# A change to a kernel

A Trainium2 kernel in Tile. Each change is traced through the code before it is run; then its result is given, and at the end why.

## The inputs

From the reference program:

~~~python
D_MODEL = 2048
BATCH = 1
SEQ = 256
DEPTH = 1
MLSTM_HEADS = 8
MLSTM_QK_DIM = 128
MLSTM_V_DIM = 256
MLSTM_QK_WIDTH = MLSTM_HEADS * MLSTM_QK_DIM
MLSTM_V_WIDTH = MLSTM_HEADS * MLSTM_V_DIM
CHUNK = 64
CONV_WIDTH = D_MODEL
CONV_GROUPS = 16
CONV_K = 3
EPS = 1e-6
SPLIT_WIDTHS = (
    MLSTM_QK_WIDTH, MLSTM_QK_WIDTH,
    MLSTM_V_WIDTH, MLSTM_V_WIDTH, MLSTM_V_WIDTH,
    MLSTM_HEADS, MLSTM_HEADS,
    CONV_WIDTH, CONV_WIDTH, CONV_WIDTH, CONV_WIDTH,
    D_MODEL, D_MODEL,
)
IN_WIDTH = sum(SPLIT_WIDTHS)
kernel_name = "hybrid_mlstm_shortconv_gated_block"
_drawn_inputs = setup_inputs
def setup_inputs(seed: int = 0) -> dict:
    key = jax.random.key(seed)
    ks = jax.random.split(key, 16)
    d = D_MODEL
    nrm = jax.random.normal
    x = nrm(ks[0], (BATCH, SEQ, d), jnp.float32)
    c = nrm(ks[1], (BATCH, d), jnp.float32)
    norm1_w = 1.0 + 0.05 * nrm(ks[2], (DEPTH, d), jnp.float32)
    w_ada = 0.3 * d ** -0.5 * nrm(ks[3], (DEPTH, d, 3 * d), jnp.float32)
    b_ada = 0.02 * nrm(ks[4], (DEPTH, 3 * d), jnp.float32)
    w_in = d ** -0.5 * nrm(ks[5], (DEPTH, d, IN_WIDTH), jnp.float32)
    b_in = 0.02 * nrm(ks[6], (DEPTH, IN_WIDTH), jnp.float32)
    offs = _split_offsets()
    f_off = offs[6]
    b_in = b_in.at[:, f_off:f_off + MLSTM_HEADS].add(jnp.linspace(3.0, 6.0, MLSTM_HEADS, dtype=jnp.float32))
    conv_w = CONV_K ** -0.5 * nrm(ks[7], (DEPTH, CONV_K, CONV_WIDTH), jnp.float32)
    headnorm_w = 1.0 + 0.05 * nrm(ks[8], (DEPTH, MLSTM_V_WIDTH), jnp.float32)
    w_proj_a = MLSTM_V_WIDTH ** -0.5 * nrm(ks[9], (DEPTH, MLSTM_V_WIDTH, d), jnp.float32)
    w_proj_b = CONV_WIDTH ** -0.5 * nrm(ks[10], (DEPTH, CONV_WIDTH, d), jnp.float32)
    w_out = d ** -0.5 * nrm(ks[11], (DEPTH, d, d), jnp.float32)
    normf_w = 1.0 + 0.05 * nrm(ks[12], (d,), jnp.float32)
    return {"x": x, "c": c, "norm1_w": norm1_w, "w_ada": w_ada, "b_ada": b_ada,
            "w_in": w_in, "b_in": b_in, "conv_w": conv_w, "headnorm_w": headnorm_w,
            "w_proj_a": w_proj_a, "w_proj_b": w_proj_b, "w_out": w_out, "normf_w": normf_w}
def setup_inputs(seed=0):
    import zlib
    import numpy as np
    out = dict(_drawn_inputs(seed))
    spreads = {}
    factors = {'norm1_w': 5.51, 'b_ada': 4.959, 'headnorm_w': 200.0}
    for name, (base, spread) in spreads.items():
        noise = np.random.default_rng([zlib.crc32(name.encode()), seed]).standard_normal(out[name].shape)
        drawn = base * np.exp(spread * noise) if base else spread * noise
        out[name] = __import__('jax').numpy.asarray(drawn.astype(out[name].dtype))
    for name, factor in factors.items():
        out[name] = (out[name] * factor).astype(out[name].dtype)
    return out
~~~

## The kernel

This version passes the check below.

~~~python
from collections import deque
from contextlib import ExitStack
import concourse.bass as bass
import concourse.tile as tile
from concourse import mybir
from concourse._compat import with_exitstack
F32 = mybir.dt.float32
F32R = mybir.dt.float32r
AF = mybir.ActivationFunctionType
ALU = mybir.AluOpType
PSUM = bass.MemoryType.PSUM
S, D, NH, DK, DV = 256, 2048, 8, 128, 256
EPS = 1e-6
VW = DV + 2
OFF = {"qk": 0, "v": 2048, "o": 4096, "z": 6144, "if": 8192, "u": 8208, "B": 10256, "C": 12304,
       "zb": 14352, "gA": 16400, "gB": 18448}
COLS = ["n1", "b_shift", "b_scale", "b_gate", "qk", "gA", "gB", "u", "B", "C", "zb", "cw0", "cw1", "cw2"]
COL = {n: 16 * i for i, n in enumerate(COLS)}
NCOL = 16 * len(COLS) + 1
ROWS = ["c", "v", "o", "z", "hn", "nf"]
SEGMENTS = [("qk", 0, 2), ("v", 0, 2), ("o", 0, 5), ("z", 0, 8), ("gA", 0, 10),
            ("qk", 2, 16), ("z", 8, 16), ("o", 5, 16), ("v", 2, 16), ("gA", 10, 16)]
ADA = (-2.5, 0.8, 0.45)
FEATURE = ("qk", "gA")
KEEP = 4
WARM = (7, 0, 4, 3, 5)
TAIL = ((0, 512), (1024, 512), (512, 256), (1536, 256), (768, 256), (1792, 256))
def units():
    for grp, k0, k1 in SEGMENTS:
        for k in range(k0, k1):
            for half in range(2):
                yield ("outer", grp, k, half)
    for i in range(2):
        yield ("if", "if", i, 0)
    for j in range(4):
        for i in range(8):
            yield ("inner", "gB", j, i)
    for j in range(4):
        for grp in ("u", "C", "B", "zb"):
            for i in range(8):
                yield ("inner", grp, j, i)
    for j in range(4):
        for grp in ("yA", "yB"):
            for i in range(8):
                yield ("inner", grp, j, i)
    for k in range(16):
        for half in range(2):
            yield ("out", "out", k, half)
UNITS = list(units())
@with_exitstack
def body(ctx: ExitStack, tc: tile.TileContext, wu, wa, xT_d, x_d, cols_d, rows_d, out_d):
    nc = tc.nc
    act, dve, pool, pe, sync = nc.scalar, nc.vector, nc.gpsimd, nc.tensor, nc.sync
    slots = ctx.enter_context(tc.tile_pool(name="slots", bufs=1))
    wp = ctx.enter_context(tc.tile_pool(name="wp", bufs=1))
    ps = ctx.enter_context(tc.tile_pool(name="ps", bufs=2, space=PSUM))
    dram = ctx.enter_context(tc.tile_pool(name="dram", bufs=1, space=bass.MemoryType.DRAM))
    ctx.enter_context(tc.manual_schedule())
    RAW, AB, HL, HD = 6, 4, 3, 2
    def slot(tag, shape, name, dt=F32):
        return slots.tile(shape, dt, name=name, tag=tag)
    def psum(tag, name):
        return ps.tile([128, 2, 512], F32, name=name, tag=tag)
    def bcast_row(name, lo=0, n=D):
        return bass.AP(tensor=rows_d.tensor, offset=rows_d.offset + ROWS.index(name) * D + lo, ap=[[0, 128], [1, n]])
    cols = slot("cols", [128, NCOL], "cols")
    ident = slot("ident", [128, 128], "ident")
    ones = slot("ones", [128, 128], "ones")
    eps_c = slot("eps", [128, 1], "eps_c")
    dummy = slot("dummy", [128, 1], "dummy")
    def col(name, i, n=1):
        return cols[:, COL[name] + i:COL[name] + i + n]
    c_b = slot("cb", [128, D], "c_b")
    xT = slot("s2", [128, 16, S], "xT")
    c_row = slot("s3", [128, D], "c_row")
    dve.memset(c_row[:, 0:1024], 0.0)
    pool.memset(c_row[:, 1024:2048], 0.0)
    dve.memset(ones, 1.0)
    dve.memset(dummy, 1.0)
    dve.memset(eps_c, EPS)
    for i in range(4):
        sync.dma_start(xT[:, 4 * i:4 * i + 4, :], xT_d[:, 4 * i:4 * i + 4, :])
        if i == 0:
            sync.dma_start(c_row[0:1, :], rows_d[ROWS.index("c"):ROWS.index("c") + 1, :])
    sync.dma_start(cols, cols_d)
    pool.affine_select(ident, ones, pattern=[[-1, 128]], compare_op=ALU.is_equal, fill=0.0, base=0,
                       channel_multiplier=1)
    identr = slot("identr", [NH, NH], "identr", F32R)
    act.activation(identr, ident[0:NH, 0:NH], AF.Copy)
    NU = len(UNITS)
    pieces = [(part, k, half) for k in range(16) for part in (1, 0) for half in range(2)]
    pieces += [(2, k, half) for k in range(16) for half in range(2)]
    stream = []
    at = [0.0] * 4
    for n in range(4, len(pieces)):
        at.append(ADA[0] if n == 4 else at[-1] + 1.0 / ADA[1 if pieces[n][0] < 2 else 2])
    nxt = 0
    for u in range(NU):
        v = max(u - HD, 0)
        need = 4 * (UNITS[v][2] + 1) if UNITS[v][0] == "outer" else 64
        while nxt < len(pieces) and (at[nxt] <= u or nxt < need):
            stream.append(("a", nxt))
            nxt += 1
        stream.append(("w", u))
    raw, head, rest, ada = {}, {}, {}, {}
    state = {"issued": 0, "done": 0, "w": 0, "a": 0}
    def issue():
        while state["issued"] < len(stream):
            what, n = stream[state["issued"]]
            if what == "w":
                if n >= state["w"] + RAW:
                    return
                raw[n] = wp.tile([128, 1024], F32, name=f"raw{n}", tag="raw", bufs=RAW)
                sync.dma_start(raw[n], wu[n])
            else:
                if n >= state["a"] + AB:
                    return
                ada[n] = wp.tile([128, 1024], F32, name=f"ada{n}", tag="ada", bufs=AB)
                part, k, half = pieces[n]
                sync.dma_start(ada[n], wa[part, k, half])
            state["issued"] += 1
    issue()
    act.activation(dummy, dummy, AF.Silu)
    warm = psum("a", "warm")
    def keep_warm(n):
        for _ in range(n):
            pe.matmul(warm[:, 0, 0:128], lhsT=ones, rhs=ones, start=True, stop=True)
    keep_warm(WARM[0])
    cps = []
    for i in range(2):
        cp = psum("g", f"c{i}")
        cps.append(cp)
        for b in range(2):
            lo = 1024 * i + 512 * b
            pe.matmul(cp[:, b, :], lhsT=ones, rhs=c_row[:, lo:lo + 512], start=True, stop=True)
    keep_warm(WARM[1])
    ssq = psum("a", "ssq")
    sqs = []
    def silu_c(j):
        act.activation(c_b[:, 1024 * j:1024 * j + 1024], cps[j].rearrange("p a n -> p (a n)"), AF.Silu)
    for i in range(4):
        sq = slot(f"s{4 + i}", [128, 4, S], f"sq{i}")
        sqs.append(sq)
        act.activation(sq, xT[:, 4 * i:4 * i + 4, :], AF.Square)
        if i % 2 == 1:
            pool.tensor_tensor(sq, sq, sqs[i - 1], op=ALU.add)
            for b in range(4):
                for t in range(2):
                    pe.matmul(ssq[:, t, 0:128], lhsT=sq[:, b, 128 * t:128 * t + 128], rhs=ones,
                              start=(i == 1 and b == 0), stop=(i == 3 and b == 3))
            keep_warm(WARM[2] if i == 1 else 0)
    silu_c(0)
    silu_c(1)
    act.activation(dummy, ones[:, 0:1], AF.Sqrt)
    rs = slot("rs", [128, 2, 1], "rs")
    rstd_b = wp.tile([128, S], F32, name="rstd_b", tag="drest", bufs=2)
    rb = psum("g", "rb")
    act.activation(rs, ssq[:, :, 0:1], AF.Sqrt, bias=eps_c, scale=1.0 / D)
    keep_warm(WARM[3])
    act.activation(dummy, warm[:, 0, 0:1], AF.Copy)
    def x_norm():
        dve.reciprocal(rs, rs)
        for t in range(2):
            dg = wp.tile([128, 128], F32, name=f"dg{t}", tag="dmat", bufs=2)
            act.activation(dg, ident, AF.Copy, scale=rs[:, t, :])
            pe.matmul(rb[:, 0, 128 * t:128 * t + 128], lhsT=ones, rhs=dg, start=(t == 0), stop=(t == 1),
                      skip_group_check=True)
        keep_warm(WARM[4])
        act.activation(rstd_b, rb[:, 0, 0:S], AF.Copy)
    bs1 = slot("bs1", [128, 16], "bs1")
    dve.tensor_scalar(bs1, cols[:, COL["b_scale"]:COL["b_scale"] + 16], 1.0, None, op0=ALU.add)
    hH = slot("s0", [128, 16, S], "hH", F32R)
    hL = slot("s1", [128, 16, S], "hL", F32R)
    acc = slot("acc", [128, 3, 16, 2], "acc")
    ab = slot("ab", [128, 2, 16], "ab")
    gate = slot("gate", [128, 16], "gate")
    def ada_piece(n):
        part, k, half = pieces[n]
        t = ada.pop(n)
        dve.scalar_tensor_tensor(t, t, 1.0, c_b[:, half * 1024:half * 1024 + 1024], op0=ALU.mult, op1=ALU.mult,
                                 accum_out=acc[:, part, k, half:half + 1])
        if n == 2:
            x_norm()
        if part == 0 and half == 1:
            a, b = ab[:, 0, k:k + 1], ab[:, 1, k:k + 1]
            dve.scalar_tensor_tensor(a, acc[:, 1, k, 0:1], bs1[:, k:k + 1], acc[:, 1, k, 1:2], op0=ALU.add, op1=ALU.add)
            dve.tensor_tensor(a, a, col("n1", k), op=ALU.mult)
            dve.scalar_tensor_tensor(b, acc[:, 0, k, 0:1], col("b_shift", k), acc[:, 0, k, 1:2], op0=ALU.add, op1=ALU.add)
            if k == 0:
                dve.tensor_tensor(xT[:, 0, :], xT[:, 0, :], rb[:, 0, 0:S], op=ALU.mult)
            if k < 15:
                pool.tensor_tensor(xT[:, k + 1, :], xT[:, k + 1, :], rstd_b, op=ALU.mult)
            act.activation(hH[:, k, :], xT[:, k, :], AF.Identity, bias=b, scale=a)
            hk = wp.tile([128, S], F32, name=f"h{k}", tag="dmat", bufs=2)
            act.activation(hk, xT[:, k, :], AF.Identity, bias=b, scale=a)
            if k == 0:
                split_head(0)
            dve.tensor_tensor(hL[:, k, :], hk, hH[:, k, :].bitcast(F32), op=ALU.subtract)
        if n == len(pieces) - 1:
            dve.tensor_tensor(gate, acc[:, 2, :, 0], acc[:, 2, :, 1], op=ALU.add)
            dve.tensor_tensor(gate, gate, cols[:, COL["b_gate"]:COL["b_gate"] + 16], op=ALU.add)
    keepH, keepL = {}, {}
    def split_head(n):
        head[n] = wp.tile([128, 1024], F32R, name=f"wh{n}", tag="wh", bufs=HL)
        dve.tensor_copy(head[n], raw[n])
    def split(n):
        kind, grp, k, half = UNITS[n]
        if kind == "out" and k >= 16 - KEEP:
            i = (k - (16 - KEEP)) * 2 + half
            head[n], rest[n] = keepH[i], keepL[i]
        else:
            if n:
                head[n] = wp.tile([128, 1024], F32R, name=f"wh{n}", tag="wh", bufs=HL)
            if kind != "if":
                rest[n] = wp.tile([128, 1024], F32R, name=f"wl{n}", tag="wl", bufs=HL)
        r = raw.pop(n)
        if n:
            act.activation(head[n], r, AF.Copy)
        if kind == "if":
            hv = head[n].rearrange("p (k c) -> p k c", k=8)[:, :, 64:128]
            rv = r.rearrange("p (k c) -> p k c", k=8)[:, :, 64:128]
            dve.tensor_tensor(hv, rv, hv.bitcast(F32), op=ALU.subtract)
            return
        dve.tensor_tensor(rest[n], r, head[n].bitcast(F32), op=ALU.subtract)
    def advance(upto):
        while state["done"] < len(stream):
            what, n = stream[state["done"]]
            if what == "w":
                if n > upto:
                    return
                split(n)
                state["w"] = n + 1
            else:
                ada_piece(n)
                state["a"] = n + 1
            state["done"] += 1
            issue()
    def mm_feature(tiles, w, j, sH, sL, k, first, last):
        wH, wL = w
        nb = 4 * len(tiles)
        def block(x):
            return x[k // 4][:, k % 4, :] if isinstance(x, list) else x[:, k, :]
        passes = ((wH, sH, first, False), (wH, sL, False, False), (wL, sH, False, last))
        for w, h, st, en in passes:
            for b in range(nb):
                o = tiles[b // 4].rearrange("p a (b n) -> p (a b) n", b=2)[:, b % 4, :]
                pe.matmul(o, lhsT=w[:, j + 128 * b:j + 128 * b + 128], rhs=block(h), start=st and b % 2 == 0,
                          stop=en and b % 2 == 1, skip_group_check=True)
    def mm_token(o, w, c0, aH, aL, k, t, first, last, banks=(0, 1)):
        wH, wL = w
        ts = slice(128 * t, 128 * t + 128)
        for a, ww, st, en in ((aH, wH, first, False), (aH, wL, False, False), (aL, wH, False, last)):
            for b in banks:
                pe.matmul(o[:, b, :], lhsT=a[:, k, ts], rhs=ww[:, c0 + 512 * b:c0 + 512 * b + 512], start=st, stop=en,
                          skip_group_check=True)
    ml = {}
    fillers = deque()
    later = deque()
    def run_fillers(n):
        for _ in range(min(n, len(fillers) + len(later))):
            (fillers or later).popleft()()
    dest = {}
    visits = {}
    def outer_begin(grp):
        if grp not in dest:
            tag = {"qk": "s3", "v": "s4", "o": "s5", "z": "s6", "gA": "s7"}[grp]
            if grp == "v":
                dest[grp] = slot(tag, [128, 2, NH, VW], "v_ext")
                dve.memset(dest[grp][:, :, :, DV:DV + 1], 1.0)
                dve.memset(dest[grp][:, :, :, DV + 1:VW], 0.0)
            elif grp in FEATURE:
                dest[grp] = slot(tag, [128, 16, S], grp)
            else:
                dest[grp] = slot(tag, [128, 2, D], grp)
        visits[grp] = visits.get(grp, 0) + 1
    def outer_evac(grp, half, tiles):
        d = dest[grp]
        for i, p in enumerate(tiles):
            if grp in FEATURE:
                b0 = half * 8 + 4 * i
                pv = p.rearrange("p a (b n) -> p (a b) n", b=2)
                if visits[grp] == 1:
                    act.activation(d[:, b0:b0 + 4, :], pv, AF.Copy)
                else:
                    dve.tensor_tensor(d[:, b0:b0 + 4, :], pv, d[:, b0:b0 + 4, :], op=ALU.add)
            else:
                if grp == "v":
                    dd = d[:, i, 4 * half:4 * half + 4, :DV]
                    pv = p.rearrange("p a (b n) -> p (a b) n", b=2)
                else:
                    dd = d[:, i, half * 1024:half * 1024 + 1024]
                    pv = p.rearrange("p a n -> p (a n)")
                if visits[grp] == 1:
                    act.activation(dd, pv, AF.Copy)
                else:
                    dve.tensor_tensor(dd, pv, dd, op=ALU.add)
    row_tiles = {}
    def row_load(row):
        def go():
            for half in range(2):
                bc = wp.tile([128, 1024], F32, name=f"{row}_{half}", tag="bc", bufs=2)
                sync.dma_start(bc, bcast_row(row, half * 1024, 1024))
                row_tiles[row, half] = bc
        return go
    def row_op(grp, row, op):
        d = dest[grp]
        def part(half, i):
            def go():
                bc = row_tiles[row, half]
                if grp == "v":
                    dd, bb = d[:, i, 4 * half:4 * half + 4, :DV], bc.rearrange("p (h n) -> p h n", h=4)
                else:
                    dd, bb = d[:, i, half * 1024:half * 1024 + 1024], bc
                dve.tensor_tensor(dd, dd, bb, op=op)
            return go
        return [part(half, i) for half in range(2) for i in range(2)]
    def activate(d, func):
        def part(i):
            return lambda: act.activation(d[:, i], d[:, i], func)
        return [part(i) for i in range(d.shape[1])]
    def idle():
        pass
    def outer_after(grp, last_visit):
        if not last_visit:
            return
        d = dest[grp]
        if grp in FEATURE:
            def biased(b):
                def go():
                    for i in (b, b + 1):
                        act.activation(d[:, i, :], d[:, i, :], AF.Sigmoid if grp == "gA" else AF.Identity, bias=col(grp, i))
                return go
            if grp == "qk":
                fillers.append(row_load("z"))
            (later if grp == "gA" else fillers).extend([biased(b) for b in range(0, 16, 2)])
            return
        parts = row_op(grp, grp, ALU.add)
        if grp == "v":
            vL = {}
            vH = slot("s2", [128, 2, NH, VW], "vH", F32R)
            ml["v"] = vH, vL
            def v_split(t, half):
                hs = slice(4 * half, 4 * half + 4)
                def go():
                    act.activation(vH[:, t, hs, :], d[:, t, hs, :], AF.Copy)
                    vL[t, half] = wp.tile([128, 4, VW], F32R, name=f"vL{t}{half}", tag="ada", bufs=AB)
                    dve.tensor_tensor(vL[t, half], d[:, t, hs, :], vH[:, t, hs, :].bitcast(F32), op=ALU.subtract)
                return go
            splits = [v_split(t, half) for half in range(2) for t in range(2)]
            fillers.extend(parts[:2] + [idle] + parts[2:] + [idle] + splits)
        elif grp == "o":
            for f in parts:
                fillers.extend([f, idle])
            fillers.append(row_load("v"))
            fillers.extend(activate(d.rearrange("p t (a n) -> p (t a) n", a=2), AF.Sigmoid))
        elif grp == "z":
            for f in parts:
                fillers.extend([f, idle])
            fillers.append(row_load("hn"))
            fillers.extend(activate(d.rearrange("p t (a n) -> p (t a) n", a=2), AF.Silu))
            for f in row_op("z", "hn", ALU.mult):
                fillers.extend([f, idle])
            fillers.append(row_load("o"))
    def gates_rows(pif):
        R = slot("cb", [NH, 8, S], "gate_rows")
        ml["R"] = R
        def row(i):
            def go():
                lo = 32 * i
                act.activation(R[:, i, :], pif[lo:lo + NH, 0, :S], AF.Identity, bias=cols[lo:lo + NH, NCOL - 1:NCOL])
                act.activation(R[:, 2 + i, :], pif[64 + lo:64 + lo + NH, 0, :S], AF.Copy)
                dve.tensor_tensor(R[:, i, :], R[:, i, :], R[:, 2 + i, :], op=ALU.add)
            return go
        fillers.extendleft([row(0), row(1)])
    def gates_math():
        R = ml["R"]
        r = [R[:, i, :] for i in range(8)]
        def one():
            dve.tensor_scalar(r[2], r[1], -1.0, None, op0=ALU.mult)
            dve.tensor_tensor(r[3], r[1], r[2], op=ALU.max)
            act.activation(r[3], r[3], AF.Exp, scale=-1.0)
        def two():
            dve.tensor_scalar(r[4], r[3], 1.0, None, op0=ALU.add)
            act.activation(r[5], r[4], AF.Ln)
            dve.tensor_scalar(r[6], r[4], -1.0, None, op0=ALU.add)
            dve.tensor_tensor(r[6], r[3], r[6], op=ALU.subtract)
            dve.reciprocal(r[7], r[4])
        def three():
            dve.tensor_tensor(r[6], r[6], r[7], op=ALU.mult)
            dve.tensor_tensor(r[5], r[5], r[6], op=ALU.add)
            dve.scalar_tensor_tensor(r[1], r[1], 0.0, r[5], op0=ALU.min, op1=ALU.subtract)
            dve.memset(r[2], 0.0)
            dve.tensor_tensor_scan(r[3], r[1], r[2], 0.0, op0=ALU.add, op1=ALU.add)
        def four():
            dve.tensor_tensor(r[0], r[0], r[3], op=ALU.subtract)
            dve.tensor_tensor_scan(r[4], r[0], r[0], 0.0, op0=ALU.max, op1=ALU.max)
            dve.tensor_scalar(r[5], r[4], -1.0, None, op0=ALU.mult)
            mr = slot("mrow", [NH, 2, S], "mrow", F32R)
            ml["mr"] = mr[:, 0, :], mr[:, 1, :]
            act.activation(mr[:, 0, :], r[5], AF.Copy)
            dve.tensor_tensor(mr[:, 1, :], r[5], mr[:, 0, :].bitcast(F32), op=ALU.subtract)
            dve.scalar_tensor_tensor(r[6], r[3], -1.0, r[4], op0=ALU.mult, op1=ALU.subtract)
        return [one, two, three, four]
    def gates_cols():
        R = ml["R"]
        pt = psum("a", "gates_t")
        for t in range(2):
            ts = slice(128 * t, 128 * t + 128)
            pe.transpose(pt[:, 0, t * 8:t * 8 + 8], R[:, 0, ts], ident[0:NH, 0:NH])
            pe.transpose(pt[:, 0, 16 + t * 8:24 + t * 8], R[:, 6, ts], ident[0:NH, 0:NH])
        gc = slot("gcols", [128, 2, 2, NH], "gcols")
        ml["a"], ml["enm"] = gc[:, 0], gc[:, 1]
        act.activation(gc[:, 0].rearrange("p t h -> p (t h)"), pt[:, 0, 0:16], AF.Copy)
        act.activation(gc[:, 1].rearrange("p t h -> p (t h)"), pt[:, 0, 16:32], AF.Exp)
        ml["ss"] = slot("ss", [128, 2, NH], "ss")
    def stage_a(h):
        qk = dest["qk"]
        ml["started"] = h + 1
        p = psum("a", f"sc{h}")
        q, k = qk[:, h, :], qk[:, NH + h, :]
        pe.matmul(p[:, 0, 0:256], lhsT=k[:, 0:128], rhs=q, start=True, stop=False, skip_group_check=True)
        pe.matmul(p[:, 0, 256:384], lhsT=k[:, 128:256], rhs=q[:, 128:256], start=False, stop=True, skip_group_check=True)
        pick = identr[:, h:h + 1].to_broadcast([NH, 128])
        pe.matmul(p[:, 1, 0:256], lhsT=pick, rhs=ml["mr"][0], start=True, stop=False)
        pe.matmul(p[:, 1, 0:256], lhsT=pick, rhs=ml["mr"][1], start=False, stop=True)
        ml["p", h] = p
    def stage_b1(h):
        p = ml["p", h]
        d = wp.tile([128, 3, 128], F32, name=f"d{h}", tag="dmat", bufs=2)
        df = d.rearrange("p a n -> p (a n)")
        for lo, hi, t in ((0, 256, 0), (256, 384, 1)):
            dve.tensor_scalar(df[:, lo:hi], p[:, 1, 128 * t:256], ml["a"][:, t, h:h + 1], 0.0, op0=ALU.add, op1=ALU.min)
        act.activation(df, df, AF.Exp)
        pool.affine_select(d[:, 0:3:2, :], d[:, 0:3:2, :], pattern=[[0, 2], [1, 128]], compare_op=ALU.is_ge,
                           fill=0.0, base=0, channel_multiplier=-1)
        ml["d", h] = d
    def stage_b2(h):
        p = ml.pop(("p", h))
        df = ml["d", h].rearrange("p a n -> p (a n)")
        dve.scalar_tensor_tensor(df, p[:, 0, 0:384], DK ** -0.5, df, op0=ALU.mult, op1=ALU.mult)
        dH = wp.tile([128, 3, 128], F32R, name=f"dh{h}", tag="dhead", bufs=2)
        dL = wp.tile([128, 3, 128], F32R, name=f"dl{h}", tag="drest", bufs=2)
        act.activation(dH, ml["d", h], AF.Copy)
        ml["d", h] = dH, dL, ml["d", h]
    def stage_b3(h):
        dH, dL, d = ml["d", h]
        dve.tensor_tensor(dL, d, dH.bitcast(F32), op=ALU.subtract)
        ml["d", h] = dH, dL
    def stage_c(h):
        dH, dL = ml.pop(("d", h))
        vH, vL = ml["v"]
        p = psum("a", f"num{h}")
        for t in range(2):
            terms = []
            for s in range(t + 1):
                vh, vl = vH[:, s, h, :], vL[s, h // 4][:, h % 4, :]
                terms += [(dH[:, t + s, :], vh), (dH[:, t + s, :], vl), (dL[:, t + s, :], vh)]
            for i, (d, v) in enumerate(terms):
                pe.matmul(p[:, t, :VW], lhsT=d, rhs=v, start=(i == 0), stop=(i == len(terms) - 1))
        ml["n", h] = p
    def stage_d(h):
        p = ml.pop(("n", h))
        o = dest["o"]
        dn = wp.tile([128, 2, 1], F32, name=f"dn{h}", tag="dn", bufs=2)
        den = p[:, :, DV:DV + 1]
        dve.scalar_tensor_tensor(dn, den, -1.0, ml["enm"][:, :, h:h + 1], op0=ALU.mult, op1=ALU.max)
        dve.tensor_tensor(dn, den, dn, op=ALU.max)
        dve.reciprocal(dn, dn)
        for t in range(2):
            ov = o[:, t, h * DV:h * DV + DV]
            dve.scalar_tensor_tensor(ov, p[:, t, :DV], dn[:, t, :], ov, op0=ALU.mult, op1=ALU.mult)
    def stage_s(h):
        o = dest["o"]
        junk = wp.tile([128, 2, DV], F32, name=f"sq_{h}", tag="bc", bufs=2)
        for t in range(2):
            act.activation(junk[:, t, :], o[:, t, h * DV:h * DV + DV], AF.Square, accum_out=ml["ss"][:, t, h:h + 1])
    def stage_e():
        ss = ml["ss"]
        act.activation(ss, ss, AF.Sqrt, bias=eps_c, scale=1.0 / DV)
        dve.reciprocal(ss, ss)
    def stage_y(h):
        o, z, ss = dest["o"], dest["z"], ml["ss"]
        for t in range(2):
            c = slice(h * DV, h * DV + DV)
            dve.scalar_tensor_tensor(o[:, t, c], o[:, t, c], ss[:, t, h:h + 1], z[:, t, c], op0=ALU.mult, op1=ALU.mult)
    def stage_t(i):
        o = dest["o"]
        if i == 0:
            ml["haH"] = slot("s3", [128, 16, S], "haH", F32R)
            ml["haL"] = []
        p = psum("a", f"yt{i}")
        pv = p.rearrange("p a (b n) -> p (a b) n", b=2)
        for b in range(4):
            for t in range(2):
                kb = 4 * i + b
                pe.transpose(pv[:, b, 128 * t:128 * t + 128], o[:, t, 128 * kb:128 * kb + 128], ident)
        hh, ll = ml["haH"][:, 4 * i:4 * i + 4, :], wp.tile([128, 4, S], F32R, name=f"haL{i}", tag="ada", bufs=AB)
        ml["haL"].append(ll)
        act.activation(hh, pv, AF.Copy)
        dve.tensor_tensor(ll, pv, hh.bitcast(F32), op=ALU.subtract)
        if i == 3:
            ml["x"] = slot("s5", [128, 2, D], "x_res")
            sync.dma_start(ml["x"], x_d.rearrange("(t p) d -> p t d", p=128))
    def queue_mlstm():
        def heads(*calls):
            live = [(f, h) for f, h in calls if 0 <= h < NH]
            def go():
                for f, h in live:
                    f(h)
            return go
        fillers.extend(gates_math())
        fillers.extend([idle, idle, gates_cols])
        for i in range(NH + 3):
            fillers.append(heads((stage_s, i - 4), (stage_b1, i - 1)))
            fillers.append(heads((stage_b2, i - 1), (stage_d, i - 3), (stage_b3, i - 1)))
            fillers.append(heads((stage_c, i - 2), (stage_a, i)))
        fillers.append(lambda: (stage_s(NH - 1), stage_e()))
        def y2(i):
            return lambda: (stage_y(i), stage_y(i + 1))
        def yt(i):
            return lambda: stage_t(i)
        fillers.extend([y2(0), y2(2), yt(0), y2(4), yt(1), y2(6), yt(2), idle, yt(3)])
    hb = {}
    def operands(grp):
        if grp == "yA":
            return ml["haH"], ml["haL"]
        if grp == "yB":
            return hb["H"], hb["L"]
        return hH, hL
    def inner_evac(grp, j, p):
        pv = p.rearrange("p a (b n) -> p (a b) n", b=2)
        blocks = [4 * j + b for b in range(4)]
        js = slice(4 * j, 4 * j + 4)
        if grp == "gB":
            if j == 0:
                hb["g"] = slot("s4", [128, 16, S], "gB")
            g = hb["g"][:, js, :]
            for b in range(4):
                act.activation(g[:, b, :], pv[:, b, :], AF.Identity, bias=col("gB", blocks[b]))
        elif grp == "u":
            if j == 0:
                hb["cv"] = slot("cb", [128, 2, 4, S], "conv_tmp")
            u = hb["cv"][:, 0]
            for b in range(4):
                act.activation(u[:, b, :], pv[:, b, :], AF.Identity, bias=col("u", blocks[b]))
        elif grp == "C":
            cu = wp.tile([128, 4, S + 2], F32, name=f"cu{j}", tag="bc", bufs=2)
            u, y = hb["cv"][:, 0], hb["cv"][:, 1]
            pool.memset(cu[:, :, 0:2], 0.0)
            for b in range(4):
                dve.scalar_tensor_tensor(cu[:, b, 2:], pv[:, b, :], col("C", blocks[b]), u[:, b, :],
                                         op0=ALU.add, op1=ALU.mult)
            def conv(b):
                def go():
                    dve.tensor_scalar(y[:, b, :], cu[:, b, 0:S], col("cw0", blocks[b]), None, op0=ALU.mult)
                    dve.scalar_tensor_tensor(y[:, b, :], cu[:, b, 1:S + 1], col("cw1", blocks[b]), y[:, b, :],
                                             op0=ALU.mult, op1=ALU.add)
                    dve.scalar_tensor_tensor(y[:, b, :], cu[:, b, 2:S + 2], col("cw2", blocks[b]), y[:, b, :],
                                             op0=ALU.mult, op1=ALU.add)
                return go
            fillers.extend([conv(b) for b in range(4)])
        elif grp == "B":
            y = hb["cv"][:, 1]
            for b in range(4):
                dve.scalar_tensor_tensor(y[:, b, :], pv[:, b, :], col("B", blocks[b]), y[:, b, :],
                                         op0=ALU.add, op1=ALU.mult)
        elif grp == "zb":
            sz, y = hb["cv"][:, 0], hb["cv"][:, 1]
            for b in range(4):
                act.activation(sz[:, b, :], pv[:, b, :], AF.Silu, bias=col("zb", blocks[b]))
            if j == 0:
                hb["H"] = slot("s2", [128, 16, S], "hbH", F32R)
                hb["L"] = slot("s6", [128, 16, S], "hbL", F32R)
            def one():
                dve.tensor_tensor(y, y, sz, op=ALU.mult)
            def two():
                act.activation(hb["H"][:, js, :], y, AF.Copy)
                dve.tensor_tensor(hb["L"][:, js, :], y, hb["H"][:, js, :].bitcast(F32), op=ALU.subtract)
            fillers.extend([one, two])
        elif grp == "yA":
            g = dest["gA"][:, js, :]
            dve.tensor_tensor(g, pv, g, op=ALU.mult)
        elif grp == "yB":
            g = hb["g"][:, js, :]
            dve.tensor_tensor(g, pv, g, op=ALU.mult)
            if j == 0:
                hb["mH"] = slot("s0", [128, 16, S], "mH", F32R)
                hb["mL"] = slot("s1", [128, 16, S], "mL", F32R)
            a = dest["gA"][:, js, :]
            def merge():
                dve.tensor_tensor(g, g, a, op=ALU.add)
            def merge_split():
                act.activation(hb["mH"][:, js, :], g, AF.Copy)
                dve.tensor_tensor(hb["mL"][:, js, :], g, hb["mH"][:, js, :].bitcast(F32), op=ALU.subtract)
            fillers.extend([merge, merge_split])
    fin = {}
    def out_prepare():
        for i, tag in enumerate(("s2", "s6")):
            t = slot(tag, [128, 4, 1024], f"keepH{i}", F32R)
            for b in range(4):
                keepH[4 * i + b] = t[:, b, :]
        for i, tag in enumerate(("s3", "s4")):
            t = slot(tag, [128, 4, 1024], f"keepL{i}", F32R)
            for b in range(4):
                keepL[4 * i + b] = t[:, b, :]
    def gate_broadcast():
        row = dram.tile([16, 128], F32, name="gate_row")
        sync.dma_start(row.rearrange("k p -> p k"), gate)
        fin["gate_b"] = slot("cb", [128, D], "gate_b")
        sync.dma_start(fin["gate_b"], bass.AP(tensor=row.tensor, offset=row.offset, ap=[[0, 128], [1, D]]))
    def norm_weights():
        for i in range(2):
            fin["nf", i] = wp.tile([128, 1024], F32, name=f"nf{i}", tag="ada", bufs=AB)
            sync.dma_start(fin["nf", i], bcast_row("nf", 1024 * i, 1024))
    def out_evac(t, lo, n, p):
        if "r" not in fin:
            fin["r"] = slot("s7", [128, 2, D], "r")
            fin["ss"] = slot("fss", [128, 2, 4], "fss")
            fin["ssl"] = slot("fssl", [128, 4], "fssl")
            fin["tot"] = slot("tot", [128, 2, 1], "tot")
        cs = slice(lo, lo + n)
        r, x = fin["r"][:, t, cs], ml["x"][:, t, cs]
        dve.tensor_tensor(r, p, fin["gate_b"][:, cs], op=ALU.mult)
        dve.tensor_tensor(r, r, x, op=ALU.add)
        if n == 512:
            ss = fin["ss"][:, t, lo // 512:lo // 512 + 1]
        else:
            i = TAIL.index((lo, n)) - len(TAIL) + 4
            ss = fin["ssl"][:, i:i + 1]
        act.activation(x, r, AF.Square, accum_out=ss)
        if not t or lo < 1536:
            pool.tensor_tensor(r, r, norm_row(lo, n), op=ALU.mult)
    def norm_row(lo, n):
        return fin["nf", lo // 1024][:, lo % 1024:lo % 1024 + n]
    def out_partial(step):
        ss, sl = fin["ss"][:, 1, :], fin["ssl"]
        if step == 0:
            dve.tensor_scalar(ss[:, 1:2], ss[:, 0:1], ss[:, 2:3], sl[:, 0:1], op0=ALU.add, op1=ALU.add)
        else:
            dve.tensor_scalar(ss[:, 1:2], ss[:, 1:2], sl[:, 1:2], sl[:, 2:3], op0=ALU.add, op1=ALU.add)
            dve.tensor_scalar(ss[:, 3:4], ss[:, 1:2], 1.0 / D, EPS, op0=ALU.mult, op1=ALU.add)
    def out_root(t):
        tot = fin["tot"][:, t, :]
        if t == 0:
            dve.tensor_reduce(tot, fin["ss"][:, t, :], axis=mybir.AxisListType.X, op=ALU.add)
            act.activation(tot, tot, AF.Sqrt, bias=eps_c, scale=1.0 / D)
        else:
            act.activation(tot, fin["ssl"][:, 3:4], AF.Sqrt, bias=fin["ss"][:, t, 3:4], scale=1.0 / D)
    def out_finish(t, chunks):
        tot = fin["tot"][:, t, :]
        if 0 in chunks:
            dve.reciprocal(tot, tot)
        for c in chunks:
            cs = slice(512 * c, 512 * c + 512)
            r = fin["r"][:, t, cs]
            if t and c == 3:
                dve.scalar_tensor_tensor(r, r, tot, norm_row(512 * c, 512), op0=ALU.mult, op1=ALU.mult)
            elif c % 2 == 0:
                dve.tensor_scalar(r, r, tot, None, op0=ALU.mult)
            else:
                act.activation(r, r, AF.Copy, scale=tot)
            sync.dma_start(out_d[128 * t:128 * t + 128, cs], r)
    cur = {}
    n_visits = {}
    for g, _, _ in SEGMENTS:
        n_visits[g] = n_visits.get(g, 0) + 1
    for n, (kind, grp, k, half) in enumerate(UNITS):
        if kind == "out" and k == 0 and half == 0:
            norm_weights()
            fillers.append(lambda: act.activation(dummy, ones[:, 0:1], AF.Sqrt))
        if kind == "out" and n + HD >= NU - 2 * KEEP and not keepH:
            out_prepare()
        advance(n + HD)
        if kind == "outer":
            seg = next(s for s in SEGMENTS if s[0] == grp and s[1] <= k < s[2])
            first, last = k == seg[1], k == seg[2] - 1
            if first:
                if half == 0:
                    outer_begin(grp)
                tag = "ga"[half]
                cur[half] = [psum(tag, f"{grp}{k}{half}{i}") for i in range(2)]
            w = (head.pop(n), rest.pop(n))
            if grp in FEATURE:
                mm_feature(cur[half], w, 0, hH, hL, k, first, last)
            else:
                for t in range(2):
                    mm_token(cur[half][t], w, 0, hH, hL, k, t, first, last)
            if last:
                outer_evac(grp, half, cur[half])
                if half == 1:
                    outer_after(grp, visits[grp] == n_visits[grp])
            run_fillers(1)
        elif kind == "if":
            w = head.pop(n)
            if k == 0:
                cur["if"] = psum("g", "if")
            o = cur["if"][:, 0, :S]
            for b in range(8):
                kk = 8 * k + b
                c = slice(128 * b, 128 * b + 128)
                pe.matmul(o, lhsT=w[:, c], rhs=hH[:, kk, :], start=(kk == 0), stop=False)
                pe.matmul(o, lhsT=w[:, c], rhs=hL[:, kk, :], start=False, stop=(kk == 15))
            if k == 1:
                gates_rows(cur["if"])
                queue_mlstm()
            run_fillers(1)
        elif kind == "inner":
            if half == 0:
                cur["g"] = psum("g", f"{grp}{k}")
            w = (head.pop(n), rest.pop(n))
            sH, sL = operands(grp)
            mm_feature([cur["g"]], w, 0, sH, sL, 2 * half, half == 0, False)
            mm_feature([cur["g"]], w, 512, sH, sL, 2 * half + 1, False, half == 7)
            if half == 7:
                while fillers and grp == "u" and k == 0 and ml["started"] < NH:
                    run_fillers(1)
                if grp == "B" or (grp == "u" and k > 0):
                    run_fillers(len(fillers))
                if grp == "yA" and k == 0:
                    run_fillers(len(fillers) + len(later))
                inner_evac(grp, k, cur["g"])
                if grp == "gB" and k == 3:
                    for j in range(4):
                        gv = hb["g"][:, 4 * j:4 * j + 4, :]
                        later.append(lambda gv=gv: act.activation(gv, gv, AF.Sigmoid))
                if grp == "yA" and k == 2:
                    fillers.append(gate_broadcast)
            run_fillers(0 if grp == "gB" and half == 7 and k == 2 else 1)
        else:
            if k == 0:
                for t in range(2):
                    cur[t, half] = psum("ga"[t], f"out{t}{half}")
            w = (head[n], rest[n])
            kept = k >= 16 - KEEP
            mm_token(cur[0, half], w, 0, hb["mH"], hb["mL"], k, 0, k == 0, k == 15)
            if kept:
                if k == 15:
                    for b in range(2):
                        out_evac(0, 1024 * half + 512 * b, 512, cur[0, half][:, b, :])
            else:
                mm_token(cur[1, half], w, 0, hb["mH"], hb["mL"], k, 1, k == 0, False)
                head.pop(n)
                rest.pop(n)
            run_fillers(len(fillers) if kept else 1)
    for lo, n in TAIL:
        half, c0 = divmod(lo, 1024)
        b, at_b = divmod(c0, 512)
        p = cur[1, half][:, b, at_b:at_b + n]
        for k in range(16 - KEEP, 16):
            u = NU - 2 * (16 - k) + half
            for a, w in ((hb["mH"], head[u]), (hb["mH"], rest[u]), (hb["mL"], head[u])):
                pe.matmul(p, lhsT=a[:, k, 128:256], rhs=w[:, c0:c0 + n], start=False,
                          stop=k == 15 and w is head[u] and a is hb["mL"], skip_group_check=True)
        out_evac(1, lo, n, p)
        if (lo, n) == TAIL[0]:
            out_root(0)
        elif (lo, n) in TAIL[2:4]:
            out_finish(0, (0, 1) if (lo, n) == TAIL[2] else (2, 3))
        if (lo, n) in (TAIL[3], TAIL[5]):
            out_partial(TAIL.index((lo, n)) - 3)
    out_root(1)
    out_finish(1, (0, 2, 1, 3))
def kernel(**inputs):
    import numpy as np
    import concourse.bacc as _bacc
    import concourse.tile as _tile
    from concourse.bass_utils import run_bass_kernel_spmd as _run
    a = {k: np.asarray(v) for k, v in inputs.items()}
    w_in, wpa, wpb, w_out = a["w_in"][0], a["w_proj_a"][0], a["w_proj_b"][0], a["w_out"][0]
    b_in = a["b_in"][0]
    w_if = np.zeros((D, 128), w_in.dtype)
    for lo in (0, 64):
        w_if[:, lo:lo + NH] = w_in[:, OFF["if"]:OFF["if"] + NH]
        w_if[:, lo + 32:lo + 32 + NH] = w_in[:, OFF["if"] + NH:OFF["if"] + 2 * NH]
    def unit(kind, grp, k, half):
        if kind == "outer":
            c = OFF[grp] + 1024 * half
            return w_in[128 * k:128 * k + 128, c:c + 1024]
        if kind == "out":
            return w_out[128 * k:128 * k + 128, 1024 * half:1024 * half + 1024]
        if kind == "if":
            return w_if[1024 * k:1024 * k + 1024].reshape(8, 128, 128).transpose(1, 0, 2).reshape(128, 1024)
        src, c = {"yA": (wpa, 0), "yB": (wpb, 0)}.get(grp, (w_in, OFF.get(grp)))
        blk = src[256 * half:256 * half + 256, c + 512 * k:c + 512 * k + 512]
        return blk.reshape(2, 128, 512).transpose(1, 0, 2).reshape(128, 1024)
    wu = np.stack([unit(*u) for u in UNITS])
    wa = np.ascontiguousarray(a["w_ada"][0].T).reshape(3, 16, 128, 2, 1024).transpose(0, 1, 3, 2, 4)
    x = a["x"][0]
    xT = np.ascontiguousarray(x.T).reshape(16, 128, S).transpose(1, 0, 2)
    def c16(v):
        return v.reshape(-1, 128).T
    b_ada = a["b_ada"][0]
    parts = {"n1": a["norm1_w"][0], "b_shift": b_ada[0:D], "b_scale": b_ada[D:2 * D], "b_gate": b_ada[2 * D:],
             "cw0": a["conv_w"][0, 0], "cw1": a["conv_w"][0, 1], "cw2": a["conv_w"][0, 2]}
    bif = np.zeros((128, 1), b_in.dtype)
    bif[0:NH, 0] = b_in[OFF["if"]:OFF["if"] + NH]
    bif[32:32 + NH, 0] = b_in[OFF["if"] + NH:OFF["if"] + 2 * NH]
    cols = np.concatenate([c16(parts[n] if n in parts else b_in[OFF[n]:OFF[n] + D]) for n in COLS] + [bif], axis=1)
    rows = np.stack([a["c"][0], b_in[OFF["v"]:OFF["v"] + D], b_in[OFF["o"]:OFF["o"] + D],
                     b_in[OFF["z"]:OFF["z"] + D], a["headnorm_w"][0], a["normf_w"]])
    arrays = {"wu": wu, "wa": wa, "xT": xT, "x": x, "cols": cols, "rows": rows}
    arrays = {k: np.ascontiguousarray(v) for k, v in arrays.items()}
    nc = _bacc.Bacc("TRN2", target_bir_lowering=False, num_devices=1, dynamic_dma_scratch_size=1024)
    aps = [nc.dram_tensor(k, v.shape, mybir.dt.from_np(v.dtype), kind="ExternalInput").ap() for k, v in arrays.items()]
    aps.append(nc.dram_tensor("out", (S, D), F32, kind="ExternalOutput").ap())
    with _tile.TileContext(nc) as tc:
        body(tc, *aps)
    r = _run(nc, [arrays], core_ids=[0])
    return r.results[0]["out"].reshape(1, S, D)
~~~

## The check

Each version is built for the chip and then run in the instruction-level simulator with its race detector on. The run must end, and the outputs must be finite and agree with the reference within bounds. A version can fail by a data race, a semaphore race, a deadlock, NaN or inf, wrong values, a read of memory that it has not written, or a refusal by the build. The simulator fills memory that was never written with NaN and refuses most reads of bytes that still belong to an earlier tile. Tile gives a tile its slot at its first write; tiles of one tag take their slots in the order in which the code first writes them, while other ready work may be reordered; a deadlock over slots is found when the kernel is built. The race detector takes semaphore waits and drains, with what follows from them, as order. Queue order serves between TensorE's matmuls and transposes, except in the row-tile case below; on another engine it does not order a compute instruction's write after an earlier compute instruction's read, whatever the distance. It also counts as data races, when nothing orders them, two engines on one PSUM bank and 32-partition quadrant, reads included; two matmuls from different row tiles of one tiling mode into one bank and quadrant; and two Pool instructions in which different Q7 cores both read or both write the same 16 partitions, the cores being counted from each operand's start partition. A wait on an engine's compute instruction covers its earlier compute instructions. Most reads of SBUF or PSUM bytes last written under another tensor's name are refused, padding included.

## Change 1, to the kernel above

~~~diff
--- before.py
+++ after.py
@@ -18,12 +18,13 @@
 COL = {n: 16 * i for i, n in enumerate(COLS)}
 NCOL = 16 * len(COLS) + 1
 ROWS = ["c", "v", "o", "z", "hn", "nf"]
-SEGMENTS = [("qk", 0, 2), ("v", 0, 2), ("o", 0, 5), ("z", 0, 8), ("gA", 0, 10),
-            ("qk", 2, 16), ("z", 8, 16), ("o", 5, 16), ("v", 2, 16), ("gA", 10, 16)]
-ADA = (-2.5, 0.8, 0.45)
+SEGMENTS = [("qk", 0, 1), ("v", 0, 2), ("o", 0, 3), ("z", 0, 6), ("gA", 0, 10),
+            ("qk", 1, 16), ("z", 6, 16), ("o", 3, 16), ("v", 2, 16), ("gA", 10, 16)]
+ADA_FIRST = (2.0, 3.0, 4.0, 4.0)
+ADA = (0.82, 0.45)
 FEATURE = ("qk", "gA")
 KEEP = 4
-WARM = (7, 0, 4, 3, 5)
+WARM = (4, 8, 4, 8, 8)
 TAIL = ((0, 512), (1024, 512), (512, 256), (1536, 256), (768, 256), (1792, 256))
 def units():
     for grp, k0, k1 in SEGMENTS:
@@ -72,16 +73,13 @@
         return cols[:, COL[name] + i:COL[name] + i + n]
     c_b = slot("cb", [128, D], "c_b")
     xT = slot("s2", [128, 16, S], "xT")
-    c_row = slot("s3", [128, D], "c_row")
-    dve.memset(c_row[:, 0:1024], 0.0)
-    pool.memset(c_row[:, 1024:2048], 0.0)
+    c_row = slot("s3", [1, D], "c_row")
     dve.memset(ones, 1.0)
     dve.memset(dummy, 1.0)
     dve.memset(eps_c, EPS)
+    sync.dma_start(c_row, rows_d[ROWS.index("c"):ROWS.index("c") + 1, :])
     for i in range(4):
         sync.dma_start(xT[:, 4 * i:4 * i + 4, :], xT_d[:, 4 * i:4 * i + 4, :])
-        if i == 0:
-            sync.dma_start(c_row[0:1, :], rows_d[ROWS.index("c"):ROWS.index("c") + 1, :])
     sync.dma_start(cols, cols_d)
     pool.affine_select(ident, ones, pattern=[[-1, 128]], compare_op=ALU.is_equal, fill=0.0, base=0,
                        channel_multiplier=1)
@@ -93,7 +91,7 @@
     stream = []
     at = [0.0] * 4
     for n in range(4, len(pieces)):
-        at.append(ADA[0] if n == 4 else at[-1] + 1.0 / ADA[1 if pieces[n][0] < 2 else 2])
+        at.append(ADA_FIRST[n - 4] if n < 8 else at[-1] + 1.0 / ADA[0 if pieces[n][0] < 2 else 1])
     nxt = 0
     for u in range(NU):
         v = max(u - HD, 0)
@@ -132,25 +130,22 @@
         cps.append(cp)
         for b in range(2):
             lo = 1024 * i + 512 * b
-            pe.matmul(cp[:, b, :], lhsT=ones, rhs=c_row[:, lo:lo + 512], start=True, stop=True)
+            pe.matmul(cp[:, b, :], lhsT=ones[0:1, :], rhs=c_row[:, lo:lo + 512], start=True, stop=True)
     keep_warm(WARM[1])
     ssq = psum("a", "ssq")
-    sqs = []
     def silu_c(j):
         act.activation(c_b[:, 1024 * j:1024 * j + 1024], cps[j].rearrange("p a n -> p (a n)"), AF.Silu)
+    silu_c(0)
+    silu_c(1)
     for i in range(4):
         sq = slot(f"s{4 + i}", [128, 4, S], f"sq{i}")
-        sqs.append(sq)
         act.activation(sq, xT[:, 4 * i:4 * i + 4, :], AF.Square)
-        if i % 2 == 1:
-            pool.tensor_tensor(sq, sq, sqs[i - 1], op=ALU.add)
-            for b in range(4):
-                for t in range(2):
-                    pe.matmul(ssq[:, t, 0:128], lhsT=sq[:, b, 128 * t:128 * t + 128], rhs=ones,
-                              start=(i == 1 and b == 0), stop=(i == 3 and b == 3))
-            keep_warm(WARM[2] if i == 1 else 0)
-    silu_c(0)
-    silu_c(1)
+        for b in range(4):
+            for t in range(2):
+                pe.matmul(ssq[:, t, 0:2], lhsT=sq[:, b, 128 * t:128 * t + 128], rhs=ones[:, 0:2],
+                          start=(i == 0 and b == 0), stop=(i == 3 and b == 3))
+        if i < 3:
+            keep_warm(WARM[2])
     act.activation(dummy, ones[:, 0:1], AF.Sqrt)
     rs = slot("rs", [128, 2, 1], "rs")
     rstd_b = wp.tile([128, S], F32, name="rstd_b", tag="drest", bufs=2)
@@ -162,13 +157,15 @@
         dve.reciprocal(rs, rs)
         for t in range(2):
             dg = wp.tile([128, 128], F32, name=f"dg{t}", tag="dmat", bufs=2)
-            act.activation(dg, ident, AF.Copy, scale=rs[:, t, :])
+            if t == 0:
+                act.activation(dg, ident, AF.Copy, scale=rs[:, t, :])
+            else:
+                dve.tensor_scalar(dg, ident, rs[:, t, :], None, op0=ALU.mult)
             pe.matmul(rb[:, 0, 128 * t:128 * t + 128], lhsT=ones, rhs=dg, start=(t == 0), stop=(t == 1),
                       skip_group_check=True)
         keep_warm(WARM[4])
         act.activation(rstd_b, rb[:, 0, 0:S], AF.Copy)
     bs1 = slot("bs1", [128, 16], "bs1")
-    dve.tensor_scalar(bs1, cols[:, COL["b_scale"]:COL["b_scale"] + 16], 1.0, None, op0=ALU.add)
     hH = slot("s0", [128, 16, S], "hH", F32R)
     hL = slot("s1", [128, 16, S], "hL", F32R)
     acc = slot("acc", [128, 3, 16, 2], "acc")
@@ -179,6 +176,8 @@
         t = ada.pop(n)
         dve.scalar_tensor_tensor(t, t, 1.0, c_b[:, half * 1024:half * 1024 + 1024], op0=ALU.mult, op1=ALU.mult,
                                  accum_out=acc[:, part, k, half:half + 1])
+        if n == 1:
+            dve.tensor_scalar(bs1, cols[:, COL["b_scale"]:COL["b_scale"] + 16], 1.0, None, op0=ALU.add)
         if n == 2:
             x_norm()
         if part == 0 and half == 1:
@@ -186,23 +185,19 @@
             dve.scalar_tensor_tensor(a, acc[:, 1, k, 0:1], bs1[:, k:k + 1], acc[:, 1, k, 1:2], op0=ALU.add, op1=ALU.add)
             dve.tensor_tensor(a, a, col("n1", k), op=ALU.mult)
             dve.scalar_tensor_tensor(b, acc[:, 0, k, 0:1], col("b_shift", k), acc[:, 0, k, 1:2], op0=ALU.add, op1=ALU.add)
-            if k == 0:
-                dve.tensor_tensor(xT[:, 0, :], xT[:, 0, :], rb[:, 0, 0:S], op=ALU.mult)
-            if k < 15:
-                pool.tensor_tensor(xT[:, k + 1, :], xT[:, k + 1, :], rstd_b, op=ALU.mult)
-            act.activation(hH[:, k, :], xT[:, k, :], AF.Identity, bias=b, scale=a)
-            hk = wp.tile([128, S], F32, name=f"h{k}", tag="dmat", bufs=2)
-            act.activation(hk, xT[:, k, :], AF.Identity, bias=b, scale=a)
+            xk = xT[:, k, :]
+            dve.scalar_tensor_tensor(xk, xk, a, rb[:, 0, 0:S] if k == 0 else rstd_b, op0=ALU.mult, op1=ALU.mult)
             if k == 0:
                 split_head(0)
-            dve.tensor_tensor(hL[:, k, :], hk, hH[:, k, :].bitcast(F32), op=ALU.subtract)
+            act.activation(hH[:, k, :], xk, AF.Identity, bias=b)
+            dve.scalar_tensor_tensor(hL[:, k, :], xk, b, hH[:, k, :].bitcast(F32), op0=ALU.add, op1=ALU.subtract)
         if n == len(pieces) - 1:
             dve.tensor_tensor(gate, acc[:, 2, :, 0], acc[:, 2, :, 1], op=ALU.add)
             dve.tensor_tensor(gate, gate, cols[:, COL["b_gate"]:COL["b_gate"] + 16], op=ALU.add)
     keepH, keepL = {}, {}
     def split_head(n):
         head[n] = wp.tile([128, 1024], F32R, name=f"wh{n}", tag="wh", bufs=HL)
-        dve.tensor_copy(head[n], raw[n])
+        act.activation(head[n], raw[n], AF.Copy)
     def split(n):
         kind, grp, k, half = UNITS[n]
         if kind == "out" and k >= 16 - KEEP:
~~~

### Trace

1. The diff, in order.
 - `SEGMENTS`: the first visits become qk 0-1, v 0-2, o 0-3, z 0-6, gA 0-10. This affects `UNITS`, the host stack `wu`, and fillers timed by unit.
 - `ADA_FIRST`/`ADA`: stream positions of the `ada` pieces (tag "ada", 4 slots).
 - `WARM`: counts of dummy matmuls into `warm` (PSUM tag "a").
 - `c_row`: now [1, D] in tag s3, no memsets, and its DMA is moved ahead of `xT`.
 - `cp` matmuls: K falls from 128 to 1 (tag "g").
 - `silu_c` moves before the squares; the Pool add is gone; `ssq` uses N=2 with 32 matmuls.
 - `dg1` is made on VectorE; `bs1` is written at piece 1.
 - `xT` is scaled in place on VectorE; `hk` is gone; `hH` takes only a bias; `hL` is one fused op.
 - `split_head` moves to ScalarE.

2. Segments. Is each k of each group covered once? qk is 0-1 and 1-16, o is 0-3 and 3-16, z is 0-6 and 6-16; v and gA are unchanged. Units per visit are 2, 4, 6, 12, 20, 30, 20, 26, 28, 12 = 160, as before. `wu` is stacked from the same `UNITS`. The qk visit of a single k has `first` and `last` both true. In `mm_feature` the first pass starts with `st and b % 2 == 0`, the third stops, and the middle pass has neither flag. `outer_evac` then copies, since `visits[grp] == 1`. The second visit starts at k=1 with `k == seg[1]` and adds into `d`. Closed.

3. Stream. At u=0, `need` = 4 gives a0..a3, w0. Then w1; `at[4]`=2 puts a4 before w2; a5 goes before w3; a6 and a7 before w4; `at[8]`=5.22 puts a8 before w6. Unit 4 is v k=1 and needs pieces 4-7; `advance(6)` passes w6, so they are done. Middle: unit 42 is gA k=9 and needs 40 pieces before w44; `at[39]` = 4+32/0.82 = 43.0. Unit 72 is qk k=15 and needs 64 before w74; `at[63]` = 72.3. Where a rate falls short, `nxt < need` forces the piece. Last: `at[95]` = 72.3+71.1 = 143.4, so a95 comes before w144.

4. Could `issue()` stall on its own limits? The first call issues a0..a3, w0, w1 and stops at a4 (4 >= 0+4). Doing a0 sets a=1 and a4 is issued. `advance` follows the same sequence as `issue`, so when an entry heads the queue, `state["w"]` or `state["a"]` equals its n, which is below n+6 or n+4. Every popped tile was therefore issued. `raw[0]`, needed by `split_head(0)` in piece 3, comes from the first call. No cycle.

5. Fillers against the new segment ends. qk ends at unit 73 with 9 fillers; z ends at 93, so `row_load("z")` ran. z queues 8+1+4+8+1 = 22 and o ends 26 units later. o queues 8+1+4 = 13 and v ends 28 later. v queues 10 and gA has 12 units. All row tiles exist before use, and the "bc" order stays z, hn, o, v. vL takes "ada" slots only after unit 147, past a95. `gate_rows` takes "cb" after the last `c_b` read. Closed.

6. `c_row` as [1, D]. Who writes what the matmul reads? The DMA writes partition 0, all 2048 columns; `rhs=c_row[:, lo:lo + 512]` reads only partition 0, and `lhsT=ones[0:1, :]` is written by the memset. K=1, M=128, N=512 fp32 fills one bank. Product 1·c on 128 rows equals the old sum with zeros. The later s3 tile, `qk`, is written in full by the evacuation copy before being read. Tag s3's size is set by its 16 KiB tiles.

7. Does K=1 introduce a row-tile conflict? The four `cp` matmuls all use the first row group and write four different banks, each unused before. The next tiles in those slots are `rb` and the qk tiles, each separated by the ScalarE read of `cp` and the release wait. So no PE order across row tiles is relied on.

8. `ssq`. Trips: i=0, b=0 starts bank t=0 and bank t=1, one start per bank; i=3, b=3 stops both. The other 28 accumulate into columns 0:2. The Trainium skill's PSUM page says the first matmul with `first_mm` clears its whole bank by quadrants, so a foreign start inside that bank would spoil it. `keep_warm` between trips starts in `warm`, a different tile, hence other banks. The sum now runs over all four `sq`, without the Pool pre-add, so the total is unchanged. The reader `ssq[:, :, 0:1]` reads a written column.

9. Queue cycles on ScalarE. `silu_c` waits for `cp`, which waits for ones and one DMA; nothing there needs a square. Squares follow, PE consumes them, `rs` follows. VectorE's `reciprocal(rs, rs)` at piece 2 waits for `rs`; ScalarE has no earlier wait on pieces. `dg0` on ScalarE waits for the reciprocal, `dg1` on VectorE follows it, PE waits for both, and `rstd_b` follows. The second read of `warm` between the `keep_warm` runs is ordered by Tile. No loop.

10. `dg1`: `tensor_scalar` with ident in SBUF and pointer `rs[:, 1, :]` as [128,1] fp32, legal. dmat holds dg0 and dg1 in 2 slots; without `hk` the next user is `stage_b1`. `bs1` is written at n=1 and first read at n=3, after `cols` lands.

11. In-place scaling: `dve.scalar_tensor_tensor(xk, xk, a, rb[:, 0, 0:S] if k == 0 else rstd_b, ...)`. Is the PSUM operand legal? One tensor input from PSUM, the other in SBUF; the Trainium skill allows at most one. The output is the same elements as in0 and the op is two-source, so the 2-port mode that breaks overlap does not apply. Earlier `xT` readers (Square) are tracked by Tile. `rb` is read by ScalarE for `rstd_b` and by VectorE; Tile serialises a bank between engines. For k=1..15 no other op scales that block: the removed Pool multiply took all of them.

12. Values: xk = x·a·rstd, hH = round(xk + b), hL = (xk + b) − hH. Op order `op0=ALU.add, op1=ALU.subtract` gives (xk + b) − hH, the right sign. ScalarE's affine with scale 1 gives the same fp32 sum. `scale=a` is correctly dropped since a is already in xk. The read of `hH` follows its write across engines, a tracked dependency. F32R output takes the same rounding as before.

13. `split_head` on ScalarE writes wh0 as F32R before hH block 0; `split(0)` skips its own allocation and subtracts `head[0]` from the raw tile. The wh order is wh0, wh1, as before. Its wait is on w0's DMA, already queued. Closed.

14. Weighing. No fault remained open. The riskiest new access is the VectorE in-place multiply of `xT` that reads `rb` from PSUM; it closes on the single PSUM input and on `rstd_b` being read from the same tile under Tile's tracking. The K=1 broadcast closes on reading only partition 0. Residual doubt is a builder rule on the [1, D] tile or N=2. The forecast is a pass.

Verdict before the run: it passes the check (chance of passing: 88 in 100).

### Result

The version passed the check. It also gave the right result on a Trainium2 chip.

## Why change 1 passed

A near version deadlocked:

~~~text
DeadlockException: Deadlock detected!
Tile v000_342 (needed by I-344, InstMatmult from kernel.py::250) is waiting for a slot of tag 'g' of pool 'ps' (bufs=2); all of that tag's slots are held by qk000_261, qk001_262.
Tile wh5_356 (needed by I-358, InstActivation from kernel.py::214) is waiting for a slot of tag 'wh' of pool 'wp' (bufs=3); all of that tag's slots are held by wh2_251, wh3_287, wh4_333.
Tile ada12_361 (needed by I-362, InstDMACopy from kernel.py::119) is waiting for a slot of tag 'ada' of pool 'wp' (bufs=4); all of that tag's slots are held by ada10_292, ada11_303, ada8_247, ada9_256.
[cut]
~~~

From that version to this one (the hunks that bear on the fault; 2 others are left out):

~~~diff
--- before.py
+++ after.py
@@ -19,6 +19,6 @@
 NCOL = 16 * len(COLS) + 1
 ROWS = ["c", "v", "o", "z", "hn", "nf"]
-SEGMENTS = [(("qk", "v"), 0, 2), (("o",), 0, 4), (("z",), 0, 7), (("gA",), 0, 10),
-            (("qk",), 2, 16), (("z",), 7, 16), (("o",), 4, 16), (("v",), 2, 16), (("gA",), 10, 16)]
+SEGMENTS = [("qk", 0, 1), ("v", 0, 2), ("o", 0, 3), ("z", 0, 6), ("gA", 0, 10),
+            ("qk", 1, 16), ("z", 6, 16), ("o", 3, 16), ("v", 2, 16), ("gA", 10, 16)]
 ADA_FIRST = (2.0, 3.0, 4.0, 4.0)
 ADA = (0.82, 0.45)
@@ -28,9 +28,8 @@
 TAIL = ((0, 512), (1024, 512), (512, 256), (1536, 256), (768, 256), (1792, 256))
 def units():
-    for grps, k0, k1 in SEGMENTS:
+    for grp, k0, k1 in SEGMENTS:
         for k in range(k0, k1):
-            for grp in grps:
-                for half in range(2):
-                    yield ("outer", grp, k, half)
+            for half in range(2):
+                yield ("outer", grp, k, half)
     for i in range(2):
         yield ("if", "if", i, 0)
@@ -676,13 +674,13 @@
                     outer_begin(grp)
                 tag = "ga"[half]
-                cur[grp, half] = [psum(tag, f"{grp}{k}{half}{i}") for i in range(2)]
+                cur[half] = [psum(tag, f"{grp}{k}{half}{i}") for i in range(2)]
             w = (head.pop(n), rest.pop(n))
             if grp in FEATURE:
-                mm_feature(cur[grp, half], w, 0, hH, hL, k, first, last)
+                mm_feature(cur[half], w, 0, hH, hL, k, first, last)
             else:
                 for t in range(2):
-                    mm_token(cur[grp, half][t], w, 0, hH, hL, k, t, first, last)
+                    mm_token(cur[half][t], w, 0, hH, hL, k, t, first, last)
             if last:
-                outer_evac(grp, half, cur[grp, half])
+                outer_evac(grp, half, cur[half])
                 if half == 1:
                     outer_after(grp, visits[grp] == n_visits[grp])
~~~

It holds because every outer group is evacuated before the next one opens. Tag "g" of pool `ps` has two slots, and each half takes two tiles: `cur[half] = [psum(tag, f"{grp}{k}{half}{i}") for i in range(2)]`. With `("qk", 0, 1)`, unit 0 is both `first` and `last`, so `outer_evac` reads `qk000` and `qk001` before unit 2 first writes `v000`.

The near version's `(("qk", "v"), 0, 2)` with its inner `for grp in grps:` gives qk k=0, v k=0, qk k=1, v k=1. Its `cur[grp, half]` keeps both groups open. The half-0 qk tiles fill "g" until unit 4 (qk k=1, half 0), the first that is `last`. Unit 2 (v k=0, half 0) comes earlier in the code and needs two more "g" slots. The message names this pair: `v000_342` waits while `qk000_261` and `qk001_262` hold the tag. The waits of `wh5_356` and `ada12_361` are likely knock-on: `wh2` to `wh4` await matmuls of units 2 to 4. The rule comes from the message: a tag has only its `bufs` slots, and a tile waits until one is released.

The trace in hindsight. The forecast was right. Step 2 came closest to deciding it, noting that the one-k qk visit has `first` and `last` both true and is copied out, but it never counted the "g" and "a" slots held when v opens, so the near version's fault was left unexamined.

Step 9 is false: "The second read of `warm`". One line reads `warm`, the `AF.Copy` into `dummy`. Step 7 is loose: `qk001` takes the slot after `rb`, so it waits on reads of `rb`, not of `cp`.

The counts in steps 3 to 5 recompute. The result settles the doubt about the [1, D] tile and N=2, in the simulator and on the chip.

To carry over. When a change regroups or reorders accumulation visits, count per PSUM tag the tiles open at each unit against `bufs`, and check that the evacuation which frees them comes in the code before the next group's first matmul.
